# Startup path: first activation tile loaded and squared in halves, with the opening order of loads, weight splits and norm steps rearranged

A Trainium2 kernel in raw Bass, reviewed for correctness before it was run.

## The reference

~~~python
import jax, jax.numpy as jnp
from jax import lax
import numpy as np
D_MODEL = 1024
BATCH = 1
SEQ = 256
DEPTH = 1
HG_HEADS = 8
HG_KEY_DIM = 128
HG_VAL_DIM = D_MODEL // HG_HEADS
HG_KEY = HG_HEADS * HG_KEY_DIM
HG_VAL = HG_HEADS * HG_VAL_DIM
HG_CHUNK = 64
SG_GROUPS = 8
SG_GROUP_DIM = 64
SG_WIDTH = SG_GROUPS * SG_GROUP_DIM
SG_CHUNK = 128
FFN_HIDDEN = ((8 * D_MODEL // 3 + 255) // 256) * 256
PLE_DIM = 256
EPS = 1e-6
IN_SPLITS = (HG_KEY, HG_KEY, HG_KEY, HG_VAL, HG_VAL, SG_WIDTH, SG_WIDTH, D_MODEL, D_MODEL)
N_IN = HG_KEY * 3 + HG_VAL * 2 + SG_WIDTH * 2 + D_MODEL * 2
def rms_norm(x, g):
    xf = x.astype(jnp.float32)
    y = xf * lax.rsqrt(jnp.mean(xf * xf, axis=-1, keepdims=True) + EPS)
    return (y * g.astype(jnp.float32)).astype(x.dtype)
def layer_norm(x, g, b):
    xf = x.astype(jnp.float32)
    mu = jnp.mean(xf, axis=-1, keepdims=True)
    xc = xf - mu
    y = xc * lax.rsqrt(jnp.mean(xc * xc, axis=-1, keepdims=True) + EPS)
    return (y * g.astype(jnp.float32) + b.astype(jnp.float32)).astype(x.dtype)
def layer_lower_bounds(gamma):
    sm = jax.nn.softmax(gamma.astype(jnp.float32), axis=0)
    return jnp.cumsum(sm, axis=0) - sm[0:1]
def _to_chunks(t):
    b, s, h, d = t.shape
    return t.reshape(b, s // HG_CHUNK, HG_CHUNK, h, d).transpose(1, 0, 3, 2, 4)
def hgrn2_direction(q, k, v, logf):
    bsz, s, h, dk = q.shape
    dv = v.shape[-1]
    mask = jnp.tril(jnp.ones((HG_CHUNK, HG_CHUNK), dtype=jnp.float32))
    def step(state, inp):
        qc, kc, vc, gc = inp
        b = jnp.cumsum(gc, axis=2)
        o_inter = jnp.einsum('bhtk,bhkv->bhtv', qc * jnp.exp(b), state)
        diff = b[:, :, :, None, :] - b[:, :, None, :, :]
        decay = jnp.exp(jnp.minimum(diff, 0.0)) * mask[:, :, None]
        scores = jnp.einsum('bhtk,bhsk,bhtsk->bhts', qc, kc, decay)
        o_intra = jnp.einsum('bhts,bhsv->bhtv', scores, vc)
        b_last = b[:, :, -1:, :]
        new_state = (jnp.exp(b_last[:, :, 0, :])[..., None] * state
                     + jnp.einsum('bhsk,bhsv->bhkv', kc * jnp.exp(b_last - b), vc))
        return new_state, o_inter + o_intra
    init = jnp.zeros((bsz, h, dk, dv), jnp.float32)
    _, o = lax.scan(step, init, (_to_chunks(q), _to_chunks(k), _to_chunks(v), _to_chunks(logf)))
    return o.transpose(1, 0, 3, 2, 4).reshape(bsz, s, h, dv)
def hgrn2_mixer(zq, zf_fwd, zf_bwd, zi, zg, lb_f, lb_b, norm_g):
    bsz, s, _ = zq.shape
    f32 = jnp.float32
    tiny = jnp.finfo(f32).tiny
    q = jax.nn.silu(zq.astype(f32)).reshape(bsz, s, HG_HEADS, HG_KEY_DIM)
    v = zi.astype(f32).reshape(bsz, s, HG_HEADS, HG_VAL_DIM)
    def gates(zf, lb):
        zf = zf.astype(f32)
        f = lb + (1.0 - lb) * jax.nn.sigmoid(zf)
        logf = jnp.log(jnp.maximum(f, tiny))
        k = (1.0 - lb) * jax.nn.sigmoid(-zf)
        return (k.reshape(bsz, s, HG_HEADS, HG_KEY_DIM), logf.reshape(bsz, s, HG_HEADS, HG_KEY_DIM))
    k_f, logf_f = gates(zf_fwd, lb_f)
    k_b, logf_b = gates(zf_bwd, lb_b)
    o_fwd = hgrn2_direction(q, k_f, v, logf_f)
    o_bwd = hgrn2_direction(q[:, ::-1], k_b[:, ::-1], v[:, ::-1], logf_b[:, ::-1])[:, ::-1]
    o = o_fwd + o_bwd
    o = rms_norm(o, norm_g.reshape(HG_HEADS, HG_VAL_DIM)).reshape(bsz, s, HG_VAL)
    return (o * jax.nn.silu(zg.astype(f32))).astype(zq.dtype)
def spatial_gating(zu, zv, w_s, b_s, ln_g, ln_b):
    bsz, s, _ = zu.shape
    u = jax.nn.gelu(zu, approximate=False)
    v = layer_norm(jax.nn.gelu(zv, approximate=False), ln_g, ln_b)
    vr = v.reshape(bsz, s // SG_CHUNK, SG_CHUNK, SG_GROUPS, SG_GROUP_DIM)
    sg = jnp.einsum('gts,bcsge->bctge', w_s, vr) + b_s.T[None, None, :, :, None]
    return u * sg.reshape(bsz, s, SG_WIDTH)
def first_inputs(seed: int = 0) -> dict:
    key = jax.random.key(seed)
    ks = jax.random.split(key, 24)
    f32 = jnp.float32
    def nrm(k, shape, scale):
        return jax.random.normal(k, shape, f32) * scale
    def gain(k, shape):
        return 1.0 + 0.05 * jax.random.normal(k, shape, f32)
    return {
        "x": nrm(ks[0], (BATCH, SEQ, D_MODEL), 1.0),
        "p": nrm(ks[1], (DEPTH, BATCH, SEQ, PLE_DIM), 1.0),
        "norm_mix_pre": gain(ks[2], (DEPTH, D_MODEL)),
        "w_in": nrm(ks[3], (DEPTH, D_MODEL, N_IN), D_MODEL ** -0.5),
        "lb_gamma_fwd": nrm(ks[4], (DEPTH, HG_KEY), 0.1),
        "lb_gamma_bwd": nrm(ks[5], (DEPTH, HG_KEY), 0.1),
        "hg_norm": gain(ks[6], (DEPTH, HG_VAL)),
        "sg_w": nrm(ks[7], (DEPTH, SG_GROUPS, SG_CHUNK, SG_CHUNK), SG_CHUNK ** -0.5),
        "sg_b": gain(ks[8], (DEPTH, SG_GROUPS, SG_CHUNK)),
        "sg_ln_g": gain(ks[9], (DEPTH, SG_WIDTH)),
        "sg_ln_b": nrm(ks[10], (DEPTH, SG_WIDTH), 0.02),
        "w_a": nrm(ks[11], (DEPTH, HG_VAL, D_MODEL), HG_VAL ** -0.5),
        "w_b": nrm(ks[12], (DEPTH, SG_WIDTH, D_MODEL), SG_WIDTH ** -0.5),
        "w_out": nrm(ks[13], (DEPTH, D_MODEL, D_MODEL), D_MODEL ** -0.5),
        "norm_mix_post": gain(ks[14], (DEPTH, D_MODEL)),
        "norm_ffn_pre": gain(ks[15], (DEPTH, D_MODEL)),
        "w_gate": nrm(ks[16], (DEPTH, D_MODEL, FFN_HIDDEN), D_MODEL ** -0.5),
        "w_up": nrm(ks[17], (DEPTH, D_MODEL, FFN_HIDDEN), D_MODEL ** -0.5),
        "w_down": nrm(ks[18], (DEPTH, FFN_HIDDEN, D_MODEL), FFN_HIDDEN ** -0.5),
        "norm_ffn_post": gain(ks[19], (DEPTH, D_MODEL)),
        "w_ple": nrm(ks[20], (DEPTH, PLE_DIM, D_MODEL), PLE_DIM ** -0.5),
        "w_ple_gate": nrm(ks[21], (DEPTH, D_MODEL, D_MODEL), D_MODEL ** -0.5),
    }
def first_block(x, p, norm_mix_pre, w_in, lb_gamma_fwd, lb_gamma_bwd, hg_norm, sg_w, sg_b,
              sg_ln_g, sg_ln_b, w_a, w_b, w_out, norm_mix_post, norm_ffn_pre, w_gate, w_up,
              w_down, norm_ffn_post, w_ple, w_ple_gate):
    lb_fwd_all = layer_lower_bounds(lb_gamma_fwd)
    lb_bwd_all = layer_lower_bounds(lb_gamma_bwd)
    offsets = [int(o) for o in np.cumsum(IN_SPLITS)[:-1]]
    for l in range(DEPTH):
        h = rms_norm(x, norm_mix_pre[l])
        z = jnp.einsum('bsd,dn->bsn', h, w_in[l])
        zq, zf_f, zf_b, zi, zg, zu, zv, ga, gb = jnp.split(z, offsets, axis=-1)
        a_out = hgrn2_mixer(zq, zf_f, zf_b, zi, zg, lb_fwd_all[l], lb_bwd_all[l], hg_norm[l])
        b_out = spatial_gating(zu, zv, sg_w[l], sg_b[l], sg_ln_g[l], sg_ln_b[l])
        merged = (jax.nn.sigmoid(ga) * jnp.einsum('bsv,vd->bsd', a_out, w_a[l])
                  + jax.nn.sigmoid(gb) * jnp.einsum('bsw,wd->bsd', b_out, w_b[l]))
        mix = jnp.einsum('bsd,de->bse', merged, w_out[l])
        x = x + rms_norm(mix, norm_mix_post[l])
        h2 = rms_norm(x, norm_ffn_pre[l])
        ff = jnp.einsum('bsf,fd->bsd',
                        jax.nn.silu(jnp.einsum('bsd,df->bsf', h2, w_gate[l]))
                        * jnp.einsum('bsd,df->bsf', h2, w_up[l]), w_down[l])
        x = x + rms_norm(ff, norm_ffn_post[l])
        x = x + (jnp.einsum('bse,ed->bsd', p[l], w_ple[l])
                 * jax.nn.sigmoid(jnp.einsum('bsd,de->bse', x, w_ple_gate[l])))
    return x
DEPTH_2 = 2
N_MIXERS = 2
FOURIER_GROUPS = 4
FOURIER_GROUP_DIM = D_MODEL // FOURIER_GROUPS
RET_HEADS = 4
RET_QK_DIM = D_MODEL // RET_HEADS
RET_V_DIM = 2 * RET_QK_DIM
RET_CHUNK = 128
ROPE_BASE = 10000.0
D_FF = -(-8 * D_MODEL // (3 * 256)) * 256
def rmsnorm(x, g):
    xf = x.astype(jnp.float32)
    y = xf * lax.rsqrt(jnp.mean(xf * xf, axis=-1, keepdims=True) + EPS)
    return (y * g.astype(jnp.float32)).astype(x.dtype)
def modulate(h, shift, scale):
    return h * (1.0 + scale[:, None, :]) + shift[:, None, :]
def fourier_mixer(h, w_o):
    B, S, D = h.shape
    hg = h.astype(jnp.float32).reshape(B, S, FOURIER_GROUPS, FOURIER_GROUP_DIM)
    f = jnp.fft.fftn(hg, axes=(1, 3), norm="ortho").real.astype(h.dtype)
    return f.reshape(B, S, D) @ w_o
def rotary(x, pos):
    half = x.shape[-1] // 2
    inv_freq = ROPE_BASE ** (-jnp.arange(half, dtype=jnp.float32) / half)
    ang = pos[:, None] * inv_freq[None, :]
    cos, sin = jnp.cos(ang), jnp.sin(ang)
    x1, x2 = x[..., :half], x[..., half:]
    return jnp.concatenate([x1 * cos - x2 * sin, x1 * sin + x2 * cos], axis=-1)
def chunk_retention(q, k, v, log_gamma, inclusive):
    B, H, S, dk = q.shape
    dv = v.shape[-1]
    C = RET_CHUNK
    N = S // C
    to_chunks = lambda a: jnp.moveaxis(a.reshape(B, H, N, C, a.shape[-1]), 2, 0)
    qc, kc, vc = to_chunks(q), to_chunks(k), to_chunks(v)
    t = jnp.arange(C)
    diff = t[:, None] - t[None, :]
    mask = (diff >= 0) if inclusive else (diff > 0)
    lg = log_gamma.astype(jnp.float32)[:, None, None]
    dmask = jnp.where(mask, jnp.exp(jnp.where(mask, diff, 0).astype(jnp.float32) * lg), 0.0)
    tf = t.astype(jnp.float32)[None, :, None]
    q_decay = jnp.exp((tf + 1.0) * lg)
    k_decay = jnp.exp((C - 1.0 - tf) * lg)
    chunk_decay = jnp.exp(C * lg)
    def step(R, xs):
        qb, kb, vb = xs
        scores = jnp.einsum('bhtd,bhsd->bhts', qb, kb) * dmask
        inner = jnp.einsum('bhts,bhsv->bhtv', scores, vb)
        cross = jnp.einsum('bhtd,bhdv->bhtv', qb, R) * q_decay
        R = R * chunk_decay + jnp.einsum('bhsd,bhsv->bhdv', kb * k_decay, vb)
        return R, inner + cross
    R0 = jnp.zeros((B, H, dk, dv), jnp.float32)
    _, out = lax.scan(step, R0, (qc, kc, vc))
    return jnp.moveaxis(out, 0, 2).reshape(B, H, S, dv)
def retention_mixer(h, w_in, w_out, log_g_fwd, log_g_bwd):
    B, S, _ = h.shape
    H, dk, dv = RET_HEADS, RET_QK_DIM, RET_V_DIM
    proj = h @ w_in
    q, k, v, g = jnp.split(proj, [H * dk, 2 * H * dk, 2 * H * dk + H * dv], axis=-1)
    heads = lambda a, d: a.astype(jnp.float32).reshape(B, S, H, d).transpose(0, 2, 1, 3)
    pos = jnp.arange(S, dtype=jnp.float32)
    q = rotary(heads(q, dk), pos)
    k = rotary(heads(k, dk), pos) * (dk ** -0.5)
    v = heads(v, dv)
    y_fwd = chunk_retention(q, k, v, log_g_fwd, True)
    flip = lambda a: jnp.flip(a, axis=2)
    y_bwd = flip(chunk_retention(flip(q), flip(k), flip(v), log_g_bwd, False))
    y = y_fwd + y_bwd
    mu = jnp.mean(y, axis=-1, keepdims=True)
    var = jnp.mean(jnp.square(y - mu), axis=-1, keepdims=True)
    y = (y - mu) * lax.rsqrt(var + EPS)
    y = y.transpose(0, 2, 1, 3).reshape(B, S, H * dv).astype(h.dtype)
    return (jax.nn.silu(g) * y) @ w_out
def swiglu(h, w_in, w_out):
    gate, up = jnp.split(h @ w_in, 2, axis=-1)
    return (jax.nn.silu(gate) * up) @ w_out
def second_inputs(seed: int = 0) -> dict:
    key = jax.random.key(seed)
    ks = jax.random.split(key, 14)
    D, F = D_MODEL, D_FF
    n_four = len(range(0, DEPTH_2, N_MIXERS))
    n_ret = len(range(1, DEPTH_2, N_MIXERS))
    ret_in_w = 2 * RET_HEADS * RET_QK_DIM + 2 * RET_HEADS * RET_V_DIM
    ret_v_w = RET_HEADS * RET_V_DIM
    nrm = lambda k, shape, s: jax.random.normal(k, shape, jnp.float32) * s
    return {
        "x": nrm(ks[0], (BATCH, SEQ, D), 1.0),
        "c": nrm(ks[1], (BATCH, D), 1.0),
        "w_ada": nrm(ks[2], (DEPTH_2, D, 6 * D), 0.5 * D ** -0.5),
        "b_ada": nrm(ks[3], (DEPTH_2, 6 * D), 0.01),
        "norm_mix_g": 1.0 + nrm(ks[4], (DEPTH_2, D), 0.02),
        "norm_ffn_g": 1.0 + nrm(ks[5], (DEPTH_2, D), 0.02),
        "w_fourier_out": nrm(ks[6], (n_four, D, D), D ** -0.5),
        "w_ret_in": nrm(ks[7], (n_ret, D, ret_in_w), D ** -0.5),
        "w_ret_out": nrm(ks[8], (n_ret, ret_v_w, D), ret_v_w ** -0.5),
        "w_ffn_in": nrm(ks[9], (DEPTH_2, D, 2 * F), D ** -0.5),
        "w_ffn_out": nrm(ks[10], (DEPTH_2, F, D), F ** -0.5),
        "final_norm_g": 1.0 + nrm(ks[11], (D,), 0.02),
        "w_ada_final": nrm(ks[12], (D, 2 * D), 0.5 * D ** -0.5),
        "b_ada_final": nrm(ks[13], (2 * D,), 0.01),
    }
def second_block(x, c, w_ada, b_ada, norm_mix_g, norm_ffn_g, w_fourier_out, w_ret_in, w_ret_out,
              w_ffn_in, w_ffn_out, final_norm_g, w_ada_final, b_ada_final):
    hidx = jnp.arange(RET_HEADS, dtype=jnp.float32)
    log_g_fwd = jnp.log1p(-jnp.exp2(-5.0 - hidx))
    log_g_bwd = jnp.flip(log_g_fwd)
    c_act = jax.nn.silu(c)
    for i in range(DEPTH_2):
        mod = c_act @ w_ada[i] + b_ada[i]
        sh1, sc1, g1, sh2, sc2, g2 = jnp.split(mod, 6, axis=-1)
        h = modulate(rmsnorm(x, norm_mix_g[i]), sh1, sc1)
        j = i // N_MIXERS
        if i % N_MIXERS == 0:
            m = fourier_mixer(h, w_fourier_out[j])
        else:
            m = retention_mixer(h, w_ret_in[j], w_ret_out[j], log_g_fwd, log_g_bwd)
        x = x + g1[:, None, :] * m
        h = modulate(rmsnorm(x, norm_ffn_g[i]), sh2, sc2)
        x = x + g2[:, None, :] * swiglu(h, w_ffn_in[i], w_ffn_out[i])
    shf, scf = jnp.split(c_act @ w_ada_final + b_ada_final, 2, axis=-1)
    return modulate(rmsnorm(x, final_norm_g), shf, scf)
def setup_inputs(seed=0):
    out = dict(first_inputs(seed))
    for name, value in second_inputs(seed + 1).items():
        if name != "x":
            out[name + "_2"] = value
    return out
def reference(
    x, p, norm_mix_pre, w_in, lb_gamma_fwd, lb_gamma_bwd, hg_norm, sg_w, sg_b, sg_ln_g, sg_ln_b,
    w_a, w_b, w_out, norm_mix_post, norm_ffn_pre, w_gate, w_up, w_down, norm_ffn_post, w_ple,
    w_ple_gate, c_2, w_ada_2, b_ada_2, norm_mix_g_2, norm_ffn_g_2, w_fourier_out_2, w_ret_in_2,
    w_ret_out_2, w_ffn_in_2, w_ffn_out_2, final_norm_g_2, w_ada_final_2, b_ada_final_2,
):
    x = first_block(
        x, p, norm_mix_pre, w_in, lb_gamma_fwd, lb_gamma_bwd, hg_norm, sg_w, sg_b, sg_ln_g,
        sg_ln_b, w_a, w_b, w_out, norm_mix_post, norm_ffn_pre, w_gate, w_up, w_down,
        norm_ffn_post, w_ple, w_ple_gate,
    )
    return second_block(
        x, c_2, w_ada_2, b_ada_2, norm_mix_g_2, norm_ffn_g_2, w_fourier_out_2, w_ret_in_2,
        w_ret_out_2, w_ffn_in_2, w_ffn_out_2, final_norm_g_2, w_ada_final_2, b_ada_final_2,
    )
_drawn_inputs = setup_inputs
def setup_inputs(seed=0):
    import zlib
    import numpy as np
    out = dict(_drawn_inputs(seed))
    spreads = {}
    factors = {'sg_b': 2.684,
     'sg_ln_b': 5.742,
     'b_ada_2': 6.359,
     'norm_mix_g_2': 8.0,
     'norm_ffn_g_2': 8.0,
     'final_norm_g_2': 2.824,
     'b_ada_final_2': 4.281}
    for name, (base, spread) in spreads.items():
        noise = np.random.default_rng([zlib.crc32(name.encode()), seed]).standard_normal(out[name].shape)
        drawn = base * np.exp(spread * noise) if base else spread * noise
        out[name] = __import__('jax').numpy.asarray(drawn.astype(out[name].dtype))
    for name, factor in factors.items():
        out[name] = (out[name] * factor).astype(out[name].dtype)
    return out
~~~

## The kernel before

This version passed the check below.

Parts that the change does not touch are left out, as marked.

~~~python
from contextlib import ExitStack
import concourse.bass as bass
from concourse import mybir
F32 = mybir.dt.float32
F32R = mybir.dt.float32r
U8 = mybir.dt.uint8
ALU = mybir.AluOpType
ACT = mybir.ActivationFunctionType
AX = mybir.AxisListType
P = 128
S = 256
TT = S // P
D = 1024
KT = D // P
FF = 2816
HALF = 130
FT = FF // P
HEADS = 8
HH = HEADS // 2
RH = 4
RV = 512
EPS = 1e-6
TINY = 1.1754943508222875e-38
WARM = 18
RAW = 3
WS = 4
GROUPS = FT // 2
STAGES = [("zu", 2), ("zv", 2), ("qa", 2), ("fa", 2), ("ba", 2), ("zi", 4), ("zg", 4),
# ... lines 29 to 33 left out
NW = 0
# ... lines 35 to 37 left out
FIRST = 2
ADA_FIRST = 1
BANKS = 4
NADA = 56
def ffn_adas(name):
    return [W0[name] + 2 * j - 1 for j in range(ADA_FIRST, GROUPS)]
ADA_TICKS = [6, 8, 18, 20, 31, 33, 37]
# ... lines 45 to 50 left out
ADA_AT = {w: a for a, w in enumerate(ADA_TICKS)}
LATE_ADA = W0["wa"] + 3
ADA_STATIC = {w: a for w, a in ADA_AT.items()
# ... lines 54 to 62 left out
ORDER = stream_order()
AT_RAW = {c: n for n, c in enumerate(ORDER)}
NRAW = len(ORDER)
COLS = {}
NCOL = 0
# ... lines 68 to 107 left out
USE, JOB, RELEASE, SPLIT = plan_psum()
# ... lines 109 to 112 left out
PIECES = 4
FINE = 2
def pieces_done(n):
    return n + 1 + (PIECES - 1) * min(n + 1, FINE)
RQ = {}
NRQ = 0
# ... lines 119 to 122 left out
SS = {q: n + 1 for n, q in enumerate(RQ[name] + t for name, k in [
    ("norm0", 2), ("mix", 4), ("ffn", 2), ("norm2", 2), ("norm3", 2), ("norm4", 2), ("norm5", 2), ("norm6", 2)]
    for t in range(k))}
def program(nc, stream, x, pT, cols, rows, sg_wT, masks, ident, dft, rot, decay, out):
    with ExitStack() as ctx:
# ... lines 128 to 192 left out
        dt = sb("dt", 88, [P, RH, 2, S])
        rt = sb("rt", 205.25, [P, 2, S])
        rab = sb("rab", 164, [P, 2, 4, S])
        gsig = sb("gsig", 118, [P, TT, D])
        plex = sb("plex", 199.25, [P, TT, D])
        outb = sb("outb", 185.25, [P, TT, D])
        gfin = sb("gfin", 193.25, [P, D])
        pair = [ctx.enter_context(nc.psum_tensor(f"pair{i}", [P, 2, 512], F32)) for i in range(2)]
        tp = [ctx.enter_context(nc.psum_tensor(f"tp{i}", [P, 512], F32)) for i in range(BANKS)]
        warm = tp[BANKS - 1]
        sems = {}
        def sem(name):
            if name not in sems:
                sems[name] = ctx.enter_context(nc.semaphore(name))
            return sems[name]
        landed = [sem(f"landed{i}") for i in range(RAW)]
        first_in = [sem(f"first_in{q}") for q in range(PIECES)]
        xn_half = sem("xn_half")
        raw_done = sem("raw_done")
        hi_done = sem("hi_done")
        w_used = sem("w_used")
        half_ready = sem("half_ready")
        evac = [sem("evac0"), sem("evac1")]
        tp_done = sem("tp_done")
        t_hi = sem("t_hi")
        lo_done = sem("lo_done")
        norm_read = sem("norm_read")
        norm_act = sem("norm_act")
        crow_in = sem("crow_in")
        ss_done = sem("ss_done")
        ms_done = sem("ms_done")
        rstd_done = sem("rstd_done")
        xn_done = sem("xn_done")
        x_ready = sem("x_ready")
        x_in = [sem("x_in0"), sem("x_in1")]
        small_in = sem("small_in")
        sgu_in = sem("sgu_in")
        hg_in = sem("hg_in")
        x_again = [sem("x_again0"), sem("x_again1")]
        prow_in = sem("prow_in")
        p_in = sem("p_in")
        dft_in = sem("dft_in")
        rot_in = sem("rot_in")
        decay_in = sem("decay_in")
        out_done = sem("out_done")
        out_ready = sem("out_ready")
        fin_done = sem("fin_done")
        last_half = sem("last_half")
        consts = sem("consts")
        zg_done = sem("zg_done")
        step = sem("step")
        a_step = sem("a_step")
        lb_e = sem("lb_e")
        ca_done = sem("ca_done")
        ln_done = sem("ln_done")
        hg_sk0 = sem("hg_sk0")
        hg_staged = sem("hg_staged")
        hg_qupd = sem("hg_qupd")
        hg_kupd = sem("hg_kupd")
        hg_tot = sem("hg_tot")
        pv_sq = sem("pv_sq")
        a_out = sem("a_out")
        b_out = sem("b_out")
        merged = sem("merged")
        silu_done = sem("silu_done")
        pt_hi = sem("pt_hi")
        pt_done = sem("pt_done")
        sig_done = sem("sig_done")
        cs_hi = sem("cs_hi")
        cs_done = sem("cs_done")
        dg_done = sem("dg_done")
        rot_done = sem("rot_done")
        mix_done = sem("mix_done")
        mix_hi = sem("mix_hi")
        mix_lo = sem("mix_lo")
        y_done = sem("y_done")
        v_hi = sem("v_hi")
        ar_his = sem("ar_his")
        ar_done = sem("ar_done")
        def colv(name, i, n=1):
            return col[:, COLS[name] + i:COLS[name] + i + n]
        def mixed(gr):
            return pair[(USE["fo"] + gr // 2) % 2][:, gr % 2, :]
        def at_least(eng, s, value):
            if value > 0:
                eng.wait_ge(s, value)
        def wait_evac(eng, use):
            eng.wait_ge(evac[use % 2], use // 2 + 1)
        def wait_landed(eng, n):
            eng.wait_ge(landed[n % RAW], 16 * (n // RAW + (n % RAW > 0)))
        block = ctx.enter_context(nc.Block())
        @block.sync
        def _(sp):
            sp.dma_start(xres[:, 0, :], x[:, 0, :]).then_inc(x_in[0], 16)
            sp.dma_start(idn[:], ident).then_inc(small_in, 16)
            sp.dma_start(xres[:, 1, :], x[:, 1, :]).then_inc(x_in[1], 16)
            sp.dma_start(col[:], cols).then_inc(small_in, 16)
            for q in range(PIECES):
                sp.dma_start(raw[:, 0, q * 512:(q + 1) * 512], stream[0][:, q * 512:(q + 1) * 512]).then_inc(first_in[q], 16)
            for n in range(1, RAW):
                sp.dma_start(raw[:, n, :], stream[n]).then_inc(landed[n], 16)
            for n in range(RAW, NRAW):
                sp.wait_ge(raw_done, pieces_done(n - RAW))
                sp.dma_start(raw[:, n % RAW, :], stream[n]).then_inc(landed[n % RAW], 16)
            for n, (t, a, b) in enumerate([(0, 0, D), (1, 0, 512), (1, 512, D)]):
                sp.wait_ge(out_ready, n + 1)
                sp.dma_start(out[t, :, a:b], outb[:, t, a:b]).then_inc(out_done, 16)
            sp.wait_ge(out_done, 48)
        @block.gpsimd
        def _(pool):
            g = nc.gpsimd
            g.memset(ones[:], 1.0)
            g.memset(expo[:], -0.5).then_inc(consts, 1)
            pool.wait_ge(consts, 1)
            def rsqrt(q, n=1, w=1):
                for r in range(q, q + n):
                    pool.wait_ge(ms_done, r + 1)
                    g.tensor_tensor(st[:, r, 2, 0:w], st[:, r, 1, 0:w], expo[:, 0:w], ALU.pow).then_inc(rstd_done, 1)
            rsqrt(RQ["norm0"], 2)
            pool.wait_ge(hi_done, pieces_done(2))
            pool.dma_start(sgw[:], sg_wT).then_inc(sgu_in, 16)
            pool.dma_start(lnrow[:, 0, :], rows[0:1, 0:512].to_broadcast([P, 512])).then_inc(sgu_in, 16)
            pool.dma_start(lnrow[:, 1, :], rows[0:1, 512:1024].to_broadcast([P, 512])).then_inc(sgu_in, 16)
            pool.wait_ge(hi_done, pieces_done(5))
            pool.dma_start(crow[:], rows[4:5, :].to_broadcast([P, D])).then_inc(crow_in, 16)
            pool.dma_start(hgrow[:].rearrange("p a b -> p (a b)"), rows[1:2, :].to_broadcast([P, D])).then_inc(hg_in, 16)
            pool.dma_start(mskf[:], masks).then_inc(hg_in, 16)
            rsqrt(RQ["ln"], 2)
            rsqrt(RQ["pva"], 2, 4)
            rsqrt(RQ["pvb"], 2, 4)
# ... lines 323 to 325 left out
            for t in range(TT):
                pool.wait_ge(tp_done, JOB["tm"] + 2 * t + 2)
                pool.dma_start(xres[:, t, :], x[:, t, :]).then_inc(x_again[t], 16)
            pool.wait_ge(merged, 2)
            pool.dma_start(praw[:], pT).then_inc(p_in, 16)
# ... lines 331 to 344 left out
        def _(pe):
# ... lines 346 to 385 left out
            def turned_head(w, use, norm, split):
# ... lines 387 to 395 left out
                for c in range(4):
                    if c < 2:
                        wait_split(split, 3 + c)
                    wide_part(w + c, use + c // 2, c % 2, 1)
            def outer(w, n, use, src, k0=0, before={}, after={}):
                m = max(0, n - 4)
                order = [(c, t) for c in range(m) for t in range(TT)] + [(c, t) for t in range(TT) for c in range(m, n)]
                for c, t in order:
# ... lines 404 to 420 left out
                    if (c, t) in after:
                        after[c, t]()
            def outer_by_halves(w, n, use, src, before, after):
                def part(c, t, half):
                    for k in range(2):
# ... lines 426 to 488 left out
            def ffn(name, jobs, norm, split):
                turned_head(W0[name], USE[name], norm, split)
                hidden(name, jobs, 0)
                for j in range(FIRST, GROUPS):
                    wide(W0[name] + 2 * j, USE[name] + j)
                    hidden(name, jobs, j - 1)
            def down(name, jobs, after, last=False):
                before = {(0, 0): lambda: wait_split(jobs, GROUPS - 2),
                          (GROUPS - 2, 0): lambda: wait_split(jobs, GROUPS - 1),
# ... lines 498 to 532 left out
            def across(half):
# ... lines 534 to 536 left out
                for s in range(2):
                    k = job + s
                    claim(k)
                    ks, qs = (kf, qf) if s == 0 else (kb, qb)
                    for hd in range(HH):
                        mm = pe.matmul(tp[k % BANKS][:, hd * P:(hd + 1) * P], ks[:, hd, s * P:(s + 1) * P],
                                       qs[:, hd, (1 - s) * P:(2 - s) * P], start=True, stop=True)
                    mm.then_inc(tp_done, 1)
            def values(half):
                pe.wait_ge(sem("p_copied"), 16 * half + 16)
                pe.wait_ge(sem("off_copied"), 2 * half + 2)
                for t in range(TT):
                    k = JOB["pva" if half == 0 else "pvb"] + t
                    claim(k)
                    for hd in range(HH):
# ... lines 552 to 559 left out
            def first_tile(t, half, ready, n):
                pe.wait_ge(ready, n)
                turn(tile_job("norm0", t, half), [xn[:, t, (4 * half + k) * P:(4 * half + k + 1) * P] for k in range(4)])
            def first_part(c, t, after={}):
                n = SPLIT[tile_job("norm0", t, c)] + 1
                for k in range(4):
                    piece = PIECES * c + k + 1
                    if t == 0:
                        pe.wait_ge(hi_done, piece)
                    if k == 0:
                        pe.wait_ge(t_hi, n)
                    out = pair[USE["zu"] % 2][:, t, :]
                    ki, tk, wk = 4 * c + k, slice(t * P, (t + 1) * P), slice(k * 512, (k + 1) * 512)
                    pe.matmul(out, ht[0][:, ki, tk], w_hi[:, c, wk], start=(c == 0 and k == 0), stop=False)
                    if t == 0:
                        pe.wait_ge(raw_done, piece)
                    pe.matmul(out, ht[0][:, ki, tk], w_lo[:, c, wk], start=False, stop=False)
                    if k == 0:
                        pe.wait_ge(lo_done, n)
                    mm = pe.matmul(out, ht[1][:, ki, tk], w_hi[:, c, wk], start=False, stop=(c == 1 and k == 3))
                    if k in after:
                        after[k]()
                if t == TT - 1:
                    mm.then_inc(w_used, 1)
            def keep_warm(n):
                for _ in range(n):
                    pe.matmul(warm[:, 384:512], ones[:], ones[:], start=True, stop=True)
            def next_halves():
                first_tile(1, 0, xn_half, 2)
                first_tile(0, 1, xn_done, 1)
            pe.wait_ge(small_in, 32)
            first_tile(0, 0, xn_half, 1)
            keep_warm(8)
            first_part(0, 0, after={0: next_halves})
            first_part(0, 1, after={1: lambda: first_tile(1, 1, xn_done, 2)})
            first_part(1, 0)
            first_part(1, 1)
            wide(W0["zv"], USE["zv"])
            for name in ("qa", "fa", "ba"):
                for c in range(2):
                    feat(W0[name] + c, USE[name], c)
                    if name == "ba" and c == 0:
                        pe.wait_ge(ln_done, 2)
                        pe.wait_ge(sgu_in, 48)
                        for t in range(TT):
                            k = JOB["sgu"] + t
                            claim(k)
                            for gr in range(8):
                                mm = pe.matmul(tp[k % BANKS][:, gr * 64:(gr + 1) * 64], sgw[:, gr, :],
                                               vg[:, t, gr * 64:(gr + 1) * 64], start=True, stop=True)
                            mm.then_inc(tp_done, 1)
            levels(0, "zi")
            for n, name in enumerate(("qb", "fb", "bb")):
                for c in range(2):
                    feat(W0[name] + c, USE[name], c)
                    if n == 0 and c == 0:
                        across(0)
                    if n == 1 and c == 1:
                        pe.wait_ge(b_out, 2)
                        for t in range(TT):
                            turn(JOB["tb"] + t, [u[:, t, k * P:(k + 1) * P] for k in range(4)])
                if n == 0:
                    wait_evac(pe, USE["zi"] + 1)
                    values(0)
            levels(1, "ga")
            wait_split("tb", 2)
            outer(W0["wb"], 2, USE["wb"], lambda part, k, t: bt[part][:, t, k * P:(k + 1) * P],
                  after={(0, 0): lambda: across(1), (1, 0): lambda: values(1),
                         (0, 1): turn_tile("ta", zg, 0, a_out, 3)})
            outer(W0["wa"], 4, USE["wa"], tiles(gt),
                  before={(0, 0): lambda: wait_split("ta", 2), (0, 1): lambda: wait_split("ta", 4)},
                  after={(1, 0): turn_tile("ta", zg, 1, a_out, 4),
                         (0, 1): turn_tile("tm", ga, 0, merged, 1)})
            outer(W0["wout"], 4, USE["wout"], tiles(ht),
                  before={(0, 0): lambda: wait_split("tm", 2), (0, 1): lambda: wait_split("tm", 4)},
                  after={(1, 0): turn_tile("tm", ga, 1, merged, 2),
                         (2, 1): turn_tile("norm1", xn, 0, xn_done, 3)})
            embed()
            ffn("ffn0", "h0", turn_tile("norm1", xn, 1, xn_done, 4), "norm1")
            down("down0", "h0", after={(GROUPS - 2, 1): turn_tile("tx", xres, 0, x_ready, 3)})
            outer(W0["pleg"], 4, USE["pleg"], tiles(ht),
                  before={(0, 0): lambda: wait_split("tx", 2), (0, 1): lambda: wait_split("tx", 4)},
                  after={(2, 0): turn_tile("tx", xres, 1, x_ready, 4),
                         (2, 1): turn_tile("norm2", xn, 0, xn_done, 5)})
            pe.wait_ge(cs_done, 1)
            def features(name, t, normed):
# ... lines 646 to 733 left out
        def _(act):
# ... lines 735 to 751 left out
            def hi(k, dst, src=None):
# ... lines 753 to 755 left out
                sc.activation(dst, src, ACT.Copy).then_inc(t_hi, 1)
            def norm_squares(q, t, n_x):
                act.wait_ge(x_ready, n_x) if n_x else act.wait_ge(x_in[t], 16)
                sc.activation(xn[:, t, :], xres[:, t, :], ACT.Square, accum_out=st[:, q, 0, 0:1]).then_inc(ss_done, 1)
            def norm_scaled(name, t, scale, shift, dst, half=1):
                k = tile_job(name, t, half)
# ... lines 762 to 778 left out
            def post_squares(q, t, w, use, halves):
# ... lines 780 to 783 left out
                sc.activation(xn[:, t, :].rearrange("p (a b) -> p a b", a=2), pair[(use + t) % 2][:], ACT.Square,
                              accum_out=st[:, q, 0, 0:1]).then_inc(ss_done, 1)
            def turned(k, dst, q, t):
                hi(k, dst[0][:, 4 * q:4 * q + 4, t * P:(t + 1) * P], _four(tp[k % BANKS][:], k))
# ... lines 788 to 793 left out
            def stage_level(half, lv):
                if lv == 0:
                    if half:
                        act.wait_ge(tp_done, JOB["pa"] + 16)
                    act.wait_ge(evac[USE["qa" if half == 0 else "qb"] % 2], USE["qa" if half == 0 else "qb"] // 2 + 1)
                    sc.activation(sq[:], qf[:], ACT.Copy).then_inc(hg_staged, 1)
                    return
# ... lines 801 to 803 left out
                at_least(act, hg_kupd, 7 * half + lv - 1)
                act.wait_ge(tp_done, JOB["pa" if half == 0 else "pb"] + 2 * lv)
                sc.activation(v[4][:, :, 1, :], v[0][:, :, 1, :], ACT.Copy)
                sc.activation(v[4][:, :, 0, :], v[1][:, :, 0, :], ACT.Copy)
                sc.activation(v[5][:, :, 0, :], v[2][:, :, 0, :], ACT.Copy)
                sc.activation(v[5][:, :, 1, :], v[3][:, :, 1, :], ACT.Copy).then_inc(hg_staged, 1)
            def across(half):
                for s in range(2):
                    k = JOB["offa" if half == 0 else "offb"] + s
                    act.wait_ge(tp_done, k + 1)
                    if half:
# ... lines 815 to 817 left out
            def value_squares(half):
                for t in range(TT):
                    k = JOB["pva" if half == 0 else "pvb"] + t
                    act.wait_ge(tp_done, k + 1)
                    if half:
                        act.wait_ge(a_out, 2)
                    sc.activation(osq[:, t, :], tp[k % BANKS][:], ACT.Square).then_inc(pv_sq, 1)
            def hidden_his(jobs, j):
                k = JOB[jobs] + j
                hi(k, gt[0][:, 2 * j:2 * j + 2, :], _two(tp[k % BANKS][:], k))
            def ffn(name, jobs):
                w, use = W0[name], USE[name]
                for j in range(GROUPS):
                    pair_ready(w + 2 * j + 1)
                    if j >= 2:
                        act.wait_ge(tp_done, JOB[jobs] + j - 1)
                    sc.activation(prod[:, j % 2, :, :], pair[(use + j) % 2][:, :, 0:256], ACT.Silu).then_inc(silu_done, 1)
                    if j:
                        hidden_his(jobs, j - 1)
                    tick(w + 2 * j)
                    tick(w + 2 * j + 1)
            def _two(a, k):
                act.wait_ge(tp_done, k + 1)
                return a.rearrange("p (a b) -> p a b", a=2)
            def gate_rows(name, row):
                for half in range(2):
                    k = JOB[name] + half
                    act.wait_ge(tp_done, k + 1)
                    sc.activation(row[:, half * 512:(half + 1) * 512], tp[k % BANKS][:], ACT.Copy).then_inc(sem("row_copied"), 1)
            def hi_piece(w, q):
                act.wait_ge(first_in[q], 16) if w == 0 else wait_landed(act, w)
                sc.activation(w_hi[:, w, q * 512:(q + 1) * 512], raw[:, w, q * 512:(q + 1) * 512],
                              ACT.Copy).then_inc(hi_done, 1)
            def first_scaled(half):
                norm_scaled("norm0", 1, colv("mix_pre", 0, 8), None, hb[:, tile_job("norm0", 1, half) % 2, :], half)
            norm_squares(RQ["norm0"], 0, 0)
            norm_squares(RQ["norm0"] + 1, 1, 0)
            for q in range(2):
                hi_piece(0, q)
            norm_hi("norm0", 0, 0)
            for q in range(2, PIECES):
                hi_piece(0, q)
            first_scaled(0)
            norm_hi("norm0", 1, 0)
            for q in range(PIECES):
                hi_piece(1, q)
            norm_hi("norm0", 0, 1)
            first_scaled(1)
            norm_hi("norm0", 1, 1)
            for w in range(2, WS):
                split_hi(w)
            act.wait_ge(lb_e, 1)
            sc.activation(lbt[:, 1, :], lbt[:, 0, :], ACT.Exp).then_inc(lb_e, 1)
            tick(0)
            pair_ready(1)
            evacuate(u[:], USE["zu"], ACT.Gelu)
            tick(1)
            tick(2)
            pair_ready(3)
            evacuate(vg[:], USE["zv"], ACT.Gelu)
            tick(3)
            def head_gates(half):
                q, f, b = ("qa", "fa", "ba") if half == 0 else ("qb", "fb", "bb")
                tick(W0[q])
                if half:
                    act.wait_ge(tp_done, JOB["offa"] + 2)
                    across(0)
                pair_ready(W0[q] + 1)
                as4 = "p a (b s) -> p (a b) s"
                sc.activation(qf[:], pair[USE[q] % 2][:].rearrange(as4, b=2), ACT.Silu).then_inc(evac[USE[q] % 2], 1)
                if half == 0:
# ... lines 889 to 907 left out
            def boundary(w, q, name, n_x, scale, shift):
                norm_squares(q, 0, n_x)
                tick(w - 3)
                tick(w - 2)
# ... lines 912 to 1078 left out
            for half in range(2):
                act.wait_ge(x_ready, 14 + half)
                part = slice(half * 512, (half + 1) * 512)
                sc.activation(xn[:, 1, part], xres[:, 1, part], ACT.Square,
                              accum_out=st[:, RQ["norm6"] + 1, 0, half:half + 1]).then_inc(ss_done, 1)
        @block.vector
        def _(dve):
            v = nc.vector
            steps = [0]
            def link(ins):
                steps[0] += 1
                ins.then_inc(step, 1)
# ... lines 1091 to 1114 left out
            def ready(use, t, w, halves):
                if t == 0:
                    dve.wait_ge(half_ready, halves)
                else:
                    dve.wait_ge(w_used, w + 1)
            def mean(q):
                dve.wait_ge(ss_done, SS[q])
                v.tensor_scalar(st[:, q, 1, 0:1], st[:, q, 0, 0:1], 1.0 / D, EPS, ALU.mult, ALU.add).then_inc(ms_done, 1)
            def mean_square(q):
                mean(q)
                dve.wait_ge(rstd_done, q + 1)
            def two(a):
                return a.rearrange("p (a b) -> p a b", a=2)
            def norm(q, t, before=None):
                if before is not None:
                    tick(before)
                mean_square(q)
                v.tensor_scalar(xn[:, t, :], xres[:, t, :], st[:, q, 2, 0:1], None, ALU.mult).then_inc(xn_done, 1)
            def scaled(name, t, scale, shift, dst, half=0):
                k = tile_job(name, t, half)
# ... lines 1135 to 1142 left out
                ins.then_inc(sem(RELEASE[k][0]), 1)
            def norm_lo(name, t, half):
                k = tile_job(name, t, half)
                dve.wait_ge(t_hi, SPLIT[k] + 1)
# ... lines 1147 to 1166 left out
            def post(q, t, use, row):
# ... lines 1168 to 1171 left out
                wait_evac(dve, use + t)
                v.tensor_tensor(xres[:, t, :], xres[:, t, :], xn[:, t, :], ALU.add).then_inc(x_ready, 1)
            def gated_post(t, use, w, halves, row, rows):
                ready(use, t, w, halves)
                dve.wait_ge(sem("row_copied"), rows)
                p = (use + t) % 2
                v.tensor_tensor(two(xn[:, t, :]), pair[p][:], two(row), ALU.mult).then_inc(evac[p], 1)
                wait_evac(dve, use + t)
                v.tensor_tensor(xres[:, t, :], xres[:, t, :], xn[:, t, :], ALU.add).then_inc(x_ready, 1)
            def mod_columns(a, b, used):
                dve.wait_ge(raw_done, pieces_done(AT_RAW["a", used - 1]))
# ... lines 1183 to 1213 left out
            def head_gates(half, read_banks):
# ... lines 1215 to 1235 left out
                if half:
                    dve.wait_ge(tp_done, JOB["pa"] + 16)
                v.tensor_tensor(sk[:], kf[:], kb[:], ALU.add).then_inc(hg_sk0, 1)
                gates(1, tb)
                dve.wait_ge(hg_staged, 8 * half + 1)
# ... lines 1241 to 1269 left out
            def take_scores(half, lv):
                for s in range(2):
                    k = JOB["pa" if half == 0 else "pb"] + 2 * lv + s
                    dve.wait_ge(tp_done, k + 1)
                    n = RELEASE[k][1]
# ... lines 1275 to 1277 left out
                                      tp[k % BANKS][:].rearrange("p (a b) -> p a b", a=HH)).then_inc(sem("p_copied"), 1)
            def head_squares(half, t):
                q = RQ["pva" if half == 0 else "pvb"] + t
                dve.wait_ge(pv_sq, 2 * half + t + 1)
                link(v.tensor_reduce(st[:, q, 0, :], osq[:, t, :].rearrange("p (a b) -> p a b", a=HH), AX.X, ALU.add))
                v.tensor_scalar(st[:, q, 1, :], st[:, q, 0, :], 1.0 / P, EPS, ALU.mult, ALU.add).then_inc(ms_done, 1)
            def head_outputs(half, t):
                q = RQ["pva" if half == 0 else "pvb"] + t
                k = JOB["pva" if half == 0 else "pvb"] + t
                dve.wait_ge(rstd_done, q + 1)
                at_least(dve, a_out, 2 * half)
                v.tensor_tensor(on[:, t, :].rearrange("p (a b) -> p a b", a=HH),
                                tp[k % BANKS][:].rearrange("p (a b) -> p a b", a=HH),
                                st[:, q, 2, :].unsqueeze(2).to_broadcast([P, HH, P]), ALU.mult).then_inc(sem("pv_read"), 1)
                dve.wait_ge(zg_done, half + 1)
                dve.wait_ge(sem("pv_read"), 2 * half + t + 1)
                z = zg[:, t, half * 512:(half + 1) * 512]
                v.tensor_tensor(z, z, on[:, t, :], ALU.mult).then_inc(a_out, 1)
            def lo_piece(w, q):
                part = slice(q * 512, (q + 1) * 512)
                dve.wait_ge(hi_done, PIECES * w + q + 1)
                v.tensor_tensor(w_lo[:, w, part], raw[:, w, part], whi32[:, w, part], ALU.subtract).then_inc(raw_done, 1)
            def first_norm(t, half, done):
                part = slice(half * 512, (half + 1) * 512)
                v.tensor_scalar(xn[:, t, part], xres[:, t, part], st[:, RQ["norm0"] + t, 2, 0:1], None,
                                ALU.mult).then_inc(done, 1)
            def first_scaled(half):
                k = tile_job("norm0", 0, half)
                scaled("norm0", 0, colv("mix_pre", 0, 8), None, hb[:, k % 2, :], half)
                dve.wait_ge(norm_read, RELEASE[k][1])
            mean_square(RQ["norm0"])
            first_norm(0, 0, xn_half)
            first_norm(0, 1, xn_done)
            dve.wait_ge(small_in, 32)
            mean(RQ["norm0"] + 1)
            first_scaled(0)
            dve.wait_ge(rstd_done, RQ["norm0"] + 2)
            first_norm(1, 0, xn_half)
            lo_piece(0, 0)
            norm_lo("norm0", 0, 0)
            for q in range(1, PIECES):
                lo_piece(0, q)
            first_norm(1, 1, xn_done)
            norm_lo("norm0", 1, 0)
            first_scaled(1)
            lo_piece(1, 0)
            norm_lo("norm0", 0, 1)
            for q in range(1, PIECES):
                lo_piece(1, q)
            norm_lo("norm0", 1, 1)
            split_lo(2)
            split_lo(3)
            gamma = colv("gamma", 0, 16)
            v.tensor_tensor(lbt[:, 0, :], gamma, gamma, ALU.subtract).then_inc(lb_e, 1)
            dve.wait_ge(lb_e, 2)
            link(v.reciprocal(lbt[:, 2, :], lbt[:, 1, :]))
            link(v.tensor_tensor(lbt[:, 3, :], lbt[:, 1, :], lbt[:, 2, :], ALU.mult))
            link(v.tensor_tensor(lbt[:, 4, :], lbt[:, 3, :], lbt[:, 3, :], ALU.subtract))
            link(v.tensor_scalar(lbt[:, 0, :], lbt[:, 4, :], -1.0, 1.0, ALU.mult, ALU.add))
            for w in range(3):
                tick(w)
            wait_evac(dve, USE["zv"])
            dve.wait_ge(sgu_in, 48)
            for t in range(TT):
                link(v.bn_stats(bn[:, t, :], vg[:, t, :]))
                link(v.bn_aggr(mv[:, t, :], bn[:, t, :]))
                q = RQ["ln"] + t
                v.tensor_scalar(st[:, q, 1, 0:1], mv[:, t, 1:2], EPS, None, ALU.add).then_inc(ms_done, 1)
                dve.wait_ge(rstd_done, q + 1)
                link(v.tensor_scalar(vg[:, t, :], vg[:, t, :], mv[:, t, 0:1], st[:, q, 2, 0:1], ALU.subtract, ALU.mult))
                link(v.tensor_tensor(vg[:, t, :], vg[:, t, :], lnrow[:, 0, :], ALU.mult))
                v.tensor_tensor(vg[:, t, :], vg[:, t, :], lnrow[:, 1, :], ALU.add).then_inc(ln_done, 1)
                tick(3 + t)
            tick(5)
            def gate_positions():
                for t in range(TT):
                    k = JOB["sgu"] + t
                    dve.wait_ge(tp_done, k + 1)
                    v.tensor_tensor(vg[:, t, :].rearrange("p (a b) -> p a b", a=8), tp[k % BANKS][:].rearrange("p (a b) -> p a b", a=8),
                                    colv("sg_b", 0, 8).unsqueeze(2).to_broadcast([P, 8, 64]), ALU.add).then_inc(sem("sgu_read"), 1)
            def gate_u():
                for t in range(TT):
                    dve.wait_ge(sem("sgu_read"), t + 1)
                    v.tensor_tensor(u[:, t, :], u[:, t, :], vg[:, t, :], ALU.mult).then_inc(b_out, 1)
            dve.wait_ge(hg_in, 32)
            link(v.tensor_copy(msk[:], mskf[:]))
            dve.wait_ge(ca_done, 1)
            head_gates(0, gate_positions)
# ... lines 1366 to 1399 left out
            def merge(t):
# ... lines 1401 to 1403 left out
                wait_evac(dve, USE["wa"] + t)
                v.tensor_tensor(ga[:, t, :], ga[:, t, :], gb[:, t, :], ALU.add).then_inc(merged, 1)
            gated_b(0)
            head_squares(1, 0)
# ... lines 1408 to 1426 left out
            def scale_norm(q, t):
                dve.wait_ge(rstd_done, q + 1)
                v.tensor_scalar(xn[:, t, :], xres[:, t, :], st[:, q, 2, 0:1], None, ALU.mult).then_inc(xn_done, 1)
            dve.wait_ge(x_again[0], 16)
            post(RQ["mix"], 0, USE["wout"], prow[:, 0, :])
# ... lines 1432 to 1471 left out
            for t in range(TT):
# ... lines 1473 to 1475 left out
                if t:
                    dft_los("dft1", 0, (0,))
                v.tensor_tensor(xres[:, t, :], xres[:, t, :], xn[:, t, :], ALU.add).then_inc(x_ready, 1)
                if t:
                    dft_los("dft1", 0, (1,))
# ... lines 1481 to 1534 left out
            for n, name in enumerate(("rq", "rk")):
                dst = qr if n == 0 else kr
                for m in range(2):
# ... lines 1538 to 1547 left out
                    v.tensor_tensor(dst[:, 2 * m:2 * m + 2, 0, :], c[:, :, 0, :], d[:, :, 1, :], ALU.subtract)
                    v.tensor_tensor(dst[:, 2 * m:2 * m + 2, 1, :], d[:, :, 0, :], c[:, :, 1, :], ALU.add).then_inc(rot_done, 1)
                    tick(W0[name] + 2 * m + 1)
            mod_columns(64, 72, 36)
# ... lines 1552 to 1583 left out
            for c in range(5):
                tick(W0["rg"] + c)
                if c < RH:
                    for t in range(TT):
# ... lines 1588 to 1590 left out
                        link(v.bn_aggr(mv[:, t, :], bn[:, t, :]))
                        v.tensor_scalar(st[:, q, 1, 0:1], mv[:, t, 1:2], EPS, None, ALU.add).then_inc(ms_done, 1)
                    for t in range(TT):
                        k, q = JOB["av"] + 2 * c + t, RQ["av"] + 2 * c + t
                        dve.wait_ge(rstd_done, q + 1)
                        v.tensor_scalar(yr[t][:, c * RV:(c + 1) * RV], tp[k % BANKS][:], mv[:, t, 0:1], st[:, q, 2, 0:1],
                                        ALU.subtract, ALU.mult).then_inc(sem("av_read"), 1)
# ... lines 1598 to 1637 left out
            dve.wait_ge(x_ready, 13)
            v.tensor_tensor(outb[:, 0, :], xres[:, 0, :], gfin[:], ALU.mult).then_inc(fin_done, 1)
            mean_square(q)
            dve.wait_ge(fin_done, 1)
            shifted(0, slice(0, D)).then_inc(out_ready, 1)
            q, use = q + 1, use + 1
            for half in range(2):
                dve.wait_ge(w_used, w + GROUPS) if half else dve.wait_ge(last_half, 1)
                part = slice(half * 512, (half + 1) * 512)
                link(v.tensor_tensor(xn[:, 1, part], pair[use % 2][:, half, :], grow[1][:, part], ALU.mult))
                v.tensor_tensor(xres[:, 1, part], xres[:, 1, part], xn[:, 1, part], ALU.add).then_inc(x_ready, 1)
                dve.wait_ge(x_ready, 14 + half)
                v.tensor_tensor(outb[:, 1, part], xres[:, 1, part], gfin[:, part], ALU.mult).then_inc(fin_done, 1)
                dve.wait_ge(ss_done, SS[q] + half)
                if half == 0:
                    link(v.tensor_scalar(st[:, q, 1, 1:2], st[:, q, 0, 0:1], 1.0 / D, EPS, ALU.mult, ALU.add))
                else:
                    v.scalar_tensor_tensor(out=st[:, q, 1, 0:1], in0=st[:, q, 0, 1:2], scalar=1.0 / D, in1=st[:, q, 1, 1:2],
                                           op0=ALU.mult, op1=ALU.add).then_inc(ms_done, 1)
            dve.wait_ge(rstd_done, q + 1)
            dve.wait_ge(fin_done, 3)
            for half in range(2):
                shifted(1, slice(half * 512, (half + 1) * 512)).then_inc(out_ready, 1)
def kernel(**inputs):
    import numpy as np
# ... lines 1663 to 1742 left out
    for name, a in arrays.items():
        arrays[name] = a = np.ascontiguousarray(a)
        args.append(nc.dram_tensor(name, a.shape, mybir.dt.from_np(a.dtype), kind="ExternalInput").ap())
    args.append(nc.dram_tensor("out", (TT, P, D), F32, kind="ExternalOutput").ap())
# ... lines 1747 to 1750 left out
~~~

## The change

The change shortens the time from launch to the first useful matmul. Tile 0 of `x` is loaded as two 512-column halves, so ScalarE can square the first half while the second is still arriving. VectorE folds the two partial sums into one mean square, with half of that arithmetic done early. The load of tile 1 moves behind the first weight piece, and the split, norm and transpose steps on ScalarE, VectorE and TensorE are reordered so the first weight piece is ready sooner.

~~~diff
--- before.py
+++ after.py
@@ -219,8 +219,9 @@
         norm_read = sem("norm_read")
         norm_act = sem("norm_act")
         crow_in = sem("crow_in")
         ss_done = sem("ss_done")
+        first_ss = sem("first_ss")
         ms_done = sem("ms_done")
         rstd_done = sem("rstd_done")
         xn_done = sem("xn_done")
         x_ready = sem("x_ready")
@@ -282,14 +283,17 @@
             eng.wait_ge(landed[n % RAW], 16 * (n // RAW + (n % RAW > 0)))
         block = ctx.enter_context(nc.Block())
         @block.sync
         def _(sp):
-            sp.dma_start(xres[:, 0, :], x[:, 0, :]).then_inc(x_in[0], 16)
+            for half in range(2):
+                part = slice(half * 512, (half + 1) * 512)
+                sp.dma_start(xres[:, 0, part], x[:, 0, part]).then_inc(x_in[0], 16)
             sp.dma_start(idn[:], ident).then_inc(small_in, 16)
-            sp.dma_start(xres[:, 1, :], x[:, 1, :]).then_inc(x_in[1], 16)
             sp.dma_start(col[:], cols).then_inc(small_in, 16)
             for q in range(PIECES):
                 sp.dma_start(raw[:, 0, q * 512:(q + 1) * 512], stream[0][:, q * 512:(q + 1) * 512]).then_inc(first_in[q], 16)
+                if q == 0:
+                    sp.dma_start(xres[:, 1, :], x[:, 1, :]).then_inc(x_in[1], 16)
             for n in range(1, RAW):
                 sp.dma_start(raw[:, n, :], stream[n]).then_inc(landed[n], 16)
             for n in range(RAW, NRAW):
                 sp.wait_ge(raw_done, pieces_done(n - RAW))
@@ -589,9 +593,9 @@
                 first_tile(0, 1, xn_done, 1)
             pe.wait_ge(small_in, 32)
             first_tile(0, 0, xn_half, 1)
             keep_warm(8)
-            first_part(0, 0, after={0: next_halves})
+            first_part(0, 0, after={1: next_halves})
             first_part(0, 1, after={1: lambda: first_tile(1, 1, xn_done, 2)})
             first_part(1, 0)
             first_part(1, 1)
             wide(W0["zv"], USE["zv"])
@@ -849,14 +853,17 @@
                 sc.activation(w_hi[:, w, q * 512:(q + 1) * 512], raw[:, w, q * 512:(q + 1) * 512],
                               ACT.Copy).then_inc(hi_done, 1)
             def first_scaled(half):
                 norm_scaled("norm0", 1, colv("mix_pre", 0, 8), None, hb[:, tile_job("norm0", 1, half) % 2, :], half)
-            norm_squares(RQ["norm0"], 0, 0)
+            for half in range(2):
+                act.wait_ge(x_in[0], 16 * half + 16)
+                part = slice(half * 512, (half + 1) * 512)
+                sc.activation(xn[:, 0, part], xres[:, 0, part], ACT.Square,
+                              accum_out=st[:, RQ["norm0"], 0, half:half + 1]).then_inc(ss_done if half else first_ss, 1)
+            hi_piece(0, 0)
             norm_squares(RQ["norm0"] + 1, 1, 0)
-            for q in range(2):
-                hi_piece(0, q)
             norm_hi("norm0", 0, 0)
-            for q in range(2, PIECES):
+            for q in range(1, PIECES):
                 hi_piece(0, q)
             first_scaled(0)
             norm_hi("norm0", 1, 0)
             for q in range(PIECES):
@@ -1304,20 +1311,27 @@
             def first_scaled(half):
                 k = tile_job("norm0", 0, half)
                 scaled("norm0", 0, colv("mix_pre", 0, 8), None, hb[:, k % 2, :], half)
                 dve.wait_ge(norm_read, RELEASE[k][1])
-            mean_square(RQ["norm0"])
+            q = RQ["norm0"]
+            dve.wait_ge(first_ss, 1)
+            link(v.tensor_scalar(st[:, q, 1, 1:2], st[:, q, 0, 0:1], 1.0 / D, EPS, ALU.mult, ALU.add))
+            dve.wait_ge(ss_done, SS[q])
+            v.scalar_tensor_tensor(out=st[:, q, 1, 0:1], in0=st[:, q, 0, 1:2], scalar=1.0 / D, in1=st[:, q, 1, 1:2],
+                                   op0=ALU.mult, op1=ALU.add).then_inc(ms_done, 1)
+            dve.wait_ge(rstd_done, q + 1)
             first_norm(0, 0, xn_half)
             first_norm(0, 1, xn_done)
             dve.wait_ge(small_in, 32)
-            mean(RQ["norm0"] + 1)
             first_scaled(0)
-            dve.wait_ge(rstd_done, RQ["norm0"] + 2)
+            lo_piece(0, 0)
+            mean(q + 1)
+            norm_lo("norm0", 0, 0)
+            lo_piece(0, 1)
+            dve.wait_ge(rstd_done, q + 2)
             first_norm(1, 0, xn_half)
-            lo_piece(0, 0)
-            norm_lo("norm0", 0, 0)
-            for q in range(1, PIECES):
-                lo_piece(0, q)
+            lo_piece(0, 2)
+            lo_piece(0, 3)
             first_norm(1, 1, xn_done)
             norm_lo("norm0", 1, 0)
             first_scaled(1)
             lo_piece(1, 0)
~~~

## The check

The check is the build for the chip, then a run in the instruction-level simulator with its race detector on. The run must end, and the outputs must be finite and agree with the reference within bounds. The ways it can end:

A. it passes
B. a data race: two accesses to the same memory (SBUF, PSUM or DRAM) that nothing orders, a PSUM bank conflict among them
C. a semaphore race: a wait that different increments can meet, or an increment or clear that is not ordered with a wait and can change what the wait sees
D. deadlock or hang: instructions wait on each other for ever, whether the build finds the cycle, the simulator stops, or the run times out
E. NaN or inf turns up in an output or on the way
F. wrong values: finite, but they differ from the reference by more than the check allows
G. a read of memory that was never written or still holds another tile's data, or an access out of bounds
H. the build refuses the kernel: no space, an operand or instruction that the hardware rules do not allow, or a check of the builder such as low-precision accumulation
I. the chip stops the program with an error

## The review, before the run

**Tile 0 load, `x_in[0]` (least trusted).** The sync engine now issues two DMAs back to back, `sp.dma_start(xres[:, 0, part], x[:, 0, part]).then_inc(x_in[0], 16)`, with no wait between them. Both raise the same semaphore, to a total of 32. ScalarE waits `act.wait_ge(x_in[0], 16 * half + 16)`, so 16 before reading columns 0:512 and 32 before reading columns 512:1024.

The wait for 32 is sound because it needs both transfers in full. The wait for 16 is not tied to the first transfer. The Trainium skill's DMA page says a transfer's 16 is made of separate increments from up to 16 engines that finish independently. It adds that two in-flight transfers on one semaphore can fill a count before the earlier one has landed. Here 10 increments from half 0 and 6 from half 1 meet the wait, and so do all 16 from half 1. ScalarE would then square columns 0:512 while some are unwritten. Issue order on one queue does not order completion.

The rest of the kernel avoids this form. `first_in[q]` has one semaphore per weight piece, and `landed[i]` one per slot, reissued only after `raw_done`. `x_in` and `x_again` have one per tile. Shared DMA semaphores in the visible code are waited at their full total: `small_in` 32, `sgu_in` 48, `hg_in` 32, `out_done` 48. The new 16-of-32 wait is the only visible exception. A race detector should object to the wait itself, even if this run's timing delivers half 0 first.

**Partial sums.** Half 0 writes `st[:, q, 0, 0:1]` and raises `first_ss`; half 1 writes `st[:, q, 0, 1:2]` and raises `ss_done`. VectorE waits `first_ss` at 1, its only increment, then `ss_done` at `SS[q]` = 1. The total of `ss_done` is unchanged, so later `SS` values hold. The intermediate in `st[:, q, 1, 1:2]` goes through `link`, as in the existing final norm. GpSimd reads only column 0 of that row, after `ms_done`.

**Numerics.** (s0/D + EPS) + s1/D is the same mean square up to rounding.

**`xn` scratch.** ScalarE's squares write `xn[:, 0, part]`. `first_norm(0, …)` overwrites it only after `rstd_done`, which follows `ms_done` and both square signals. Tile 1 is ordered the same way by `dve.wait_ge(rstd_done, q + 2)`.

**Deadlock.**
- TensorE reaches `next_halves` after k=1, which needs `hi_done` 2, `raw_done` 2 and the first `lo_done`.
- VectorE issues `lo_piece(0, 0)`, `mean(q + 1)`, `norm_lo("norm0", 0, 0)` and `lo_piece(0, 1)` before `first_norm(1, 0, xn_half)`. Nothing before that point needs tile 1's transpose.
- ScalarE does `hi_piece(0, 0)`, tile 1's squares, `norm_hi("norm0", 0, 0)` and `hi_piece(0, 1)` before `first_scaled(0)`, which needs that transpose. No cycle appears.

**Counts.** `hi_done`, `raw_done`, `t_hi`, `lo_done`, `xn_half` and `xn_done` are raised in the same sequence by the same engines as before. `raw_done` still rises by pieces 0 to 3, so the stream refill is unaffected.

**Tile 1 load.** It moves behind weight piece 0 but keeps its own `x_in[1]` and its wait of 16.

**`hb` and PSUM reuse.** Job order is unchanged. The second use of `hb[1]` follows the (1,1) transpose, which TensorE issues after waiting for (1,0)'s `lo_done`. The warm-up bank is written by TensorE before its transpose job.

**Names and shapes.** `q = RQ["norm0"]` survives until the later `for q` loop, and every use of `q + 1` and `q + 2` comes before that. The slices are in range, and `st` already holds up to four columns.

Chances: A 8%, B 7%, C 81%, D 1%, E 0.5%, F 0.5%, G 1%, H 0.5%, I 0.5%.

Forecast: C

## The result

The version failed with a semaphore race.

~~~text
SemaphoreRace: Activation (I-6921) waits for semaphore $126 x_in0 >= 16, which can be met by SP (I-133) (incremented it to 16) and also by SP (I-134) (incremented it to 32): on hardware the wait may pass after either.
~~~

## The repair

A later version passed the same check. Against the failing version:

~~~diff
--- before.py
+++ after.py
@@ -215,18 +215,19 @@
         evac = [sem("evac0"), sem("evac1")]
         tp_done = sem("tp_done")
         t_hi = sem("t_hi")
         lo_done = sem("lo_done")
         norm_read = sem("norm_read")
         norm_act = sem("norm_act")
         crow_in = sem("crow_in")
         ss_done = sem("ss_done")
         first_ss = sem("first_ss")
+        x_half = sem("x_half")
         ms_done = sem("ms_done")
         rstd_done = sem("rstd_done")
         xn_done = sem("xn_done")
         x_ready = sem("x_ready")
         x_in = [sem("x_in0"), sem("x_in1")]
         small_in = sem("small_in")
         sgu_in = sem("sgu_in")
         hg_in = sem("hg_in")
         x_again = [sem("x_again0"), sem("x_again1")]
@@ -280,19 +281,19 @@
         def wait_evac(eng, use):
             eng.wait_ge(evac[use % 2], use // 2 + 1)
         def wait_landed(eng, n):
             eng.wait_ge(landed[n % RAW], 16 * (n // RAW + (n % RAW > 0)))
         block = ctx.enter_context(nc.Block())
         @block.sync
         def _(sp):
             for half in range(2):
                 part = slice(half * 512, (half + 1) * 512)
-                sp.dma_start(xres[:, 0, part], x[:, 0, part]).then_inc(x_in[0], 16)
+                sp.dma_start(xres[:, 0, part], x[:, 0, part]).then_inc(x_in[0] if half else x_half, 16)
             sp.dma_start(idn[:], ident).then_inc(small_in, 16)
             sp.dma_start(col[:], cols).then_inc(small_in, 16)
             for q in range(PIECES):
                 sp.dma_start(raw[:, 0, q * 512:(q + 1) * 512], stream[0][:, q * 512:(q + 1) * 512]).then_inc(first_in[q], 16)
                 if q == 0:
                     sp.dma_start(xres[:, 1, :], x[:, 1, :]).then_inc(x_in[1], 16)
             for n in range(1, RAW):
                 sp.dma_start(raw[:, n, :], stream[n]).then_inc(landed[n], 16)
             for n in range(RAW, NRAW):
@@ -849,19 +850,19 @@
                     act.wait_ge(tp_done, k + 1)
                     sc.activation(row[:, half * 512:(half + 1) * 512], tp[k % BANKS][:], ACT.Copy).then_inc(sem("row_copied"), 1)
             def hi_piece(w, q):
                 act.wait_ge(first_in[q], 16) if w == 0 else wait_landed(act, w)
                 sc.activation(w_hi[:, w, q * 512:(q + 1) * 512], raw[:, w, q * 512:(q + 1) * 512],
                               ACT.Copy).then_inc(hi_done, 1)
             def first_scaled(half):
                 norm_scaled("norm0", 1, colv("mix_pre", 0, 8), None, hb[:, tile_job("norm0", 1, half) % 2, :], half)
             for half in range(2):
-                act.wait_ge(x_in[0], 16 * half + 16)
+                act.wait_ge(x_in[0] if half else x_half, 16)
                 part = slice(half * 512, (half + 1) * 512)
                 sc.activation(xn[:, 0, part], xres[:, 0, part], ACT.Square,
                               accum_out=st[:, RQ["norm0"], 0, half:half + 1]).then_inc(ss_done if half else first_ss, 1)
             hi_piece(0, 0)
             norm_squares(RQ["norm0"] + 1, 1, 0)
             norm_hi("norm0", 0, 0)
             for q in range(1, PIECES):
                 hi_piece(0, q)
             first_scaled(0)
~~~

## Which parts matter

Each of these was run through the same check:

- only the part of the repair at lines 224 to 224 (from `ms_done = sem("ms_done")`) of the failing version: failed with a semaphore race, as before
- the repair without its part at lines 289 to 289 (from `sp.dma_start(xres[:, 0, part], x[:, 0, part]).then_inc(x_in[0], 16)`) of the failing version: deadlocked ("DeadlockException: Deadlock detected! / simulate(): machine quiescent with 55 timeline(s) still parked — deadlock: /   core 0 I-145: parked on SemWait { wait: SyncWait { sync_type: semaphore, id: 108, ant_name: Some("raw_done"), wait_mode: sem_ge_imm, wait_value: Some(4), wait_reg: None }, receive_overhead_ns: 0 }")
- the repair without its part at lines 858 to 858 (from `act.wait_ge(x_in[0], 16 * half + 16)`) of the failing version: deadlocked ("DeadlockException: Deadlock detected! / simulate(): machine quiescent with 57 timeline(s) still parked — deadlock: /   core 0 I-145: parked on SemWait { wait: SyncWait { sync_type: semaphore, id: 108, ant_name: Some("raw_done"), wait_mode: sem_ge_imm, wait_value: Some(4), wait_reg: None }, receive_overhead_ns: 0 }")

## Why

**The fault.** The change splits the load of tile 0 into two DMAs that raise one semaphore. The sync engine runs `sp.dma_start(xres[:, 0, part], x[:, 0, part]).then_inc(x_in[0], 16)` for half 0 and then half 1, with no wait between them. ScalarE waits `act.wait_ge(x_in[0], 16 * half + 16)` before squaring each half.

On the trip for half 0 the wait is for 16; on the trip for half 1 it is for 32. The two DMAs raise the semaphore to 32 in all. The wait for 32 needs both in full, so it names a single state. The wait for 16 is meant to say that the first DMA has landed, but the number does not carry that meaning.

Nothing makes the second DMA wait until ScalarE has passed its first wait. Both transfers can therefore be in flight against that wait, and either one's increment can bring the count to 16 or beyond.

This is what the tool reports. The Activation wait at 16 is the half 0 trip. I-133 and I-134 are the two SP transfers, raising the count to 16 and to 32.

**What the repair does.** It adds `x_half = sem("x_half")`. It then changes both ends:

- The load becomes `.then_inc(x_in[0] if half else x_half, 16)`.
- The wait becomes `act.wait_ge(x_in[0] if half else x_half, 16)`.

Each of these two waits now has exactly one DMA that can meet it, at that DMA's full count. This cures the fault: the wait before columns 0:512 now depends on the transfer that writes them. Later readers of tile 0 stay covered. VectorE's `first_norm(0, 0, xn_half)` comes after `rstd_done`, which follows `first_ss` and `ss_done`, and ScalarE raises those after the two waits.

**What the part runs show.** The declaration alone failed with the same race, since nothing used the new semaphore. The two other edits are needed together.

- *Without the edited load.* Nothing raises `x_half`, so ScalarE parks at its half 0 wait and never raises `first_ss`. VectorE's `dve.wait_ge(first_ss, 1)` stands before its first `lo_piece`, so `raw_done` never rises.
- *Without the edited wait.* Only half 1 raises `x_in[0]`, to 16, so ScalarE's half 1 wait for 32 is never met. That wait stands before the square that raises `ss_done`. VectorE's wait on `ss_done` again stands before its first `lo_piece`.

Both runs print I-145 parked on `raw_done` at 4. This fits the sync engine's first refill wait, which follows the opening loads: `pieces_done(0)` is 0 + 1 + 3 × 1 = 4. That wait is where the stall shows; the cause is ScalarE's unmet wait further up the chain.

**Lines with no part in it.** These all remain unchanged in the version that passed:

- the `first_ss` handshake and the two-part mean square;
- the tile 1 load placed after weight piece 0;
- `first_part(0, 0, after={1: next_halves})`;
- the new order of `hi_piece`, `lo_piece` and norm calls.

**Not settled.** No run shows whether stale values would have been read in the simulator. Keeping one semaphore and waiting for 32 on both trips should also remove the ambiguity, at the cost of the overlap; not run.

## On a chip

It could do harm on a chip: ScalarE could square columns of `xres` that have not landed, giving a wrong mean square and wrong output without an error. This rests on the Trainium skill's DMA page, which reports stale data on trn2 when two DMAs in flight shared one semaphore; this kernel was not shown on a chip.

## The review in hindsight

The review was right, and its deciding step was to ask which increments can meet the first wait: "The wait for 16 is not tied to the first transfer." It then compared this with the kernel's own habit of one semaphore per `first_in` piece and waits at full totals elsewhere, which isolated the new 16-of-32 wait. It also said the checker would object to the wait itself, whatever the run's timing.

One detail is doubtful. The review says the wait is met by "all 16 from half 1". If both transfers use the same 16 DMA engines, as 128 partitions suggest, an engine's half 1 increment lands only after that engine's half 0 writes. Sixteen increments from half 1 would then mean half 0 had landed. The mixed count the review gave first, 10 from half 0 and 6 from half 1, is the case that carries the argument: six engines' shares of half 0 may still be missing.

## What to carry to other kernels

When one load is split so that a consumer can start on the first part, check whether the parts share a semaphore and whether any wait asks for less than the full total while the other part may be in flight. With no wait between the two DMAs, such a wait does not identify which transfer landed, even when both are issued in order on one queue. Give each part its own semaphore, waited at that part's full count, and change the increment and the wait together: here either one alone deadlocked.
